# A change to a kernel

A Trainium2 kernel in raw Bass. Each change is traced through the code before it is run; then its result is given, and at the end why.

## The inputs

From the reference program:

~~~python
D_MODEL = 2048
BATCH = 1
SEQ = 512
DEPTH = 2
PLE_DIM = 256
HEAD_DIM = 128
NSA_HEADS = D_MODEL // 256
NSA_KV_GROUPS = 2
NSA_HPG = NSA_HEADS // NSA_KV_GROUPS
NSA_WIDTH = NSA_HEADS * HEAD_DIM
KV_W = NSA_KV_GROUPS * HEAD_DIM
CMP_LEN = 32
CMP_STRIDE = 16
SEL_BLOCK = 64
SEL_TOPK = 16
WINDOW = 512
Q_BLOCK = 128
HG_HEADS = D_MODEL // 256
HG_DK = 128
HG_DV = 128
HG_WIDTH = HG_HEADS * HG_DV
HG_CHUNK = 64
CONV_CH = D_MODEL
CONV_K = 31
N_EVEN = (DEPTH + 1) // 2
N_ODD = DEPTH // 2
DEEPNORM_ALPHA = (2.0 * DEPTH) ** 0.25
DEEPNORM_BETA = (8.0 * DEPTH) ** -0.25
LN_EPS = 1e-5
EVEN_SPLITS = (NSA_WIDTH, KV_W, KV_W, KV_W, KV_W, KV_W, KV_W, NSA_HEADS * 3, NSA_WIDTH,
               HG_HEADS * HG_DK, HG_HEADS * HG_DK, HG_WIDTH, HG_WIDTH)
EVEN_IN = sum(EVEN_SPLITS)
kernel_name = "hybrid_nsa_hgrn2_conformer_deepnorm"
_drawn_inputs = setup_inputs
def setup_inputs(seed: int = 0) -> dict:
    key = jax.random.key(seed)
    ks = jax.random.split(key, 24)
    def nrm(k, shape, scale):
        return jax.random.normal(k, shape, jnp.float32) * scale
    cw = CMP_LEN * HEAD_DIM
    return {
        'x': nrm(ks[0], (BATCH, SEQ, D_MODEL), 1.0),
        'p': nrm(ks[1], (DEPTH, BATCH, SEQ, PLE_DIM), 1.0),
        'ev_w_in': nrm(ks[2], (N_EVEN, D_MODEL, EVEN_IN), D_MODEL ** -0.5),
        'ev_cmp_pe_k': nrm(ks[3], (N_EVEN, CMP_LEN, HEAD_DIM), 0.1),
        'ev_cmp_w1_k': nrm(ks[4], (N_EVEN, cw, HEAD_DIM), cw ** -0.5),
        'ev_cmp_w2_k': nrm(ks[5], (N_EVEN, HEAD_DIM, HEAD_DIM), HEAD_DIM ** -0.5),
        'ev_cmp_pe_v': nrm(ks[6], (N_EVEN, CMP_LEN, HEAD_DIM), 0.1),
        'ev_cmp_w1_v': nrm(ks[7], (N_EVEN, cw, HEAD_DIM), cw ** -0.5),
        'ev_cmp_w2_v': nrm(ks[8], (N_EVEN, HEAD_DIM, HEAD_DIM), HEAD_DIM ** -0.5),
        'ev_hg_norm': 1.0 + nrm(ks[9], (N_EVEN, HG_WIDTH), 0.1),
        'hgrn_lb': nrm(ks[10], (N_EVEN, HG_HEADS * HG_DK), 1.0),
        'ev_w_out': nrm(ks[11], (N_EVEN, NSA_WIDTH + HG_WIDTH, D_MODEL),
                        (NSA_WIDTH + HG_WIDTH) ** -0.5 * DEEPNORM_BETA),
        'od_w_in': nrm(ks[12], (N_ODD, D_MODEL, 3 * CONV_CH), D_MODEL ** -0.5),
        'od_conv_w': nrm(ks[13], (N_ODD, CONV_K, CONV_CH), CONV_K ** -0.5),
        'od_conv_b': nrm(ks[14], (N_ODD, CONV_CH), 0.02),
        'od_ln_g': 1.0 + nrm(ks[15], (N_ODD, CONV_CH), 0.1),
        'od_ln_b': nrm(ks[16], (N_ODD, CONV_CH), 0.02),
        'od_w_out': nrm(ks[17], (N_ODD, CONV_CH, D_MODEL), CONV_CH ** -0.5 * DEEPNORM_BETA),
        'post_ln_g': 1.0 + nrm(ks[18], (DEPTH, D_MODEL), 0.1),
        'post_ln_b': nrm(ks[19], (DEPTH, D_MODEL), 0.02),
        'ple_w': nrm(ks[20], (DEPTH, PLE_DIM, D_MODEL), PLE_DIM ** -0.5),
        'ple_gate_w': nrm(ks[21], (DEPTH, D_MODEL, D_MODEL), D_MODEL ** -0.5),
    }
def setup_inputs(seed=0):
    import zlib
    import numpy as np
    out = dict(_drawn_inputs(seed))
    spreads = {}
    factors = {'ev_cmp_pe_k': 8.0,
     'ev_cmp_w1_k': 8.0,
     'ev_cmp_w2_k': 8.0,
     'ev_cmp_pe_v': 8.0,
     'ev_hg_norm': 4.736,
     'od_conv_b': 8.0,
     'od_ln_g': 3.973,
     'od_ln_b': 24.696}
    for name, (base, spread) in spreads.items():
        noise = np.random.default_rng([zlib.crc32(name.encode()), seed]).standard_normal(out[name].shape)
        drawn = base * np.exp(spread * noise) if base else spread * noise
        out[name] = __import__('jax').numpy.asarray(drawn.astype(out[name].dtype))
    for name, factor in factors.items():
        out[name] = (out[name] * factor).astype(out[name].dtype)
    return out
~~~

## The kernel

This version passes the check below. Parts that the changes do not touch are left out, as marked.

~~~python
import numpy as np
from contextlib import ExitStack
import concourse.bass as bass
from concourse import mybir
P = 128
T = 512
D = 2048
KC = D // P
NT = T // P
HEADS = 8
GROUPS = 2
HPG = HEADS // GROUPS
CMP_LEN, CMP_STRIDE = 32, 16
NCMP = T // CMP_STRIDE - 1
# ... lines 15 to 31 left out
W_TILES = 177
G_PLE = ((61, 85), (157, 181))
# ... lines 34 to 45 stand in the diff
C_CB = C_CG + KC
C_CBIAS = C_CB + KC
# ... lines 48 to 58 left out
def constants():
    t = np.arange(P)[:, None]
    slope = np.broadcast_to(2.0 ** (-8.0 * np.arange(1, HEADS + 1) / HEADS), (P, HEADS))
    seen = (t >= CMP_LEN - 1).astype(np.float32)
    x = np.arange(T)[None, :] - (T - P) - t
    dist = np.where(x <= 0, x, NEG)
    end = np.arange(NCMP) * CMP_STRIDE + CMP_LEN - 1
    tt = np.arange(NT)[None, :, None] * P + t[:, :, None]
    distc = np.where(end <= tt, end - tt, NEG).reshape(P, -1)
# ... lines 68 to 78 stand in the diff
    var_sum=1, ln_step=6, var=1, ln_log=1, ln_guess=1, diag_d=1, diag_r=1, mean_spread=1, dev_spread=1, less_mean=16, normed=16)
class Idx:
# ... lines 81 to 84 left out
    def half(self, off=0):
# ... lines 86 to 94 left out
def build(nc, xT, wall, w1, w2, pT, par_in, masks_in, out):
    F = mybir.dt.float32
    R = mybir.dt.float32r
# ... lines 98 to 101 left out
    x2_dram = nc.dram_tensor("x2_residual", [P, KC * T], F).ap()
    with ExitStack() as ctx:
        def sb(name, shape, dt=F):
            return ctx.enter_context(nc.sbuf_tensor(name, shape, dt))
        sems = {}
        def S(name):
            if name not in sems:
                sems[name] = ctx.enter_context(nc.semaphore(name))
            return sems[name]
        w_raw = sb("w_raw", [P, 2, D])
        w_hi = sb("w_hi", [P, 2, D], R)
        w_lo = sb("w_lo", [P, 2, D], R)
        a_hi = sb("a_hi", [P, KC, T], R)
        a_lo = sb("a_lo", [P, KC, T], R)
        Y = sb("Y", [P, KC * T])
        Z = sb("Z", [P, KC * T])
# ... lines 118 to 130 stand in the diff
        gates = sb("gates", [P, 3 * HEADS, NT])
        mx = sb("mx", [P, 12])
        nmx = sb("nmx", [P, 12])
        rsum = sb("rsum", [P, 12])
        rg = sb("rg", [P, 12])
        eglast = sb("eglast", [P, NT])
        stat = sb("stat", [P, 5 * NT])
        lb = sb("lb", [P, 4, HEADS])
        ident = par[:, C_ID:C_ID + P]
        def pcol(c, j):
            return par[:, ds(j + c, 1)] if not isinstance(j, int) else par[:, c + j:c + j + 1]
        def chunk(buf, j):
            return buf[:, ds(j * T, T)] if not isinstance(j, int) else buf[:, j * T:(j + 1) * T]
# ... lines 144 to 155 stand in the diff
        kpT = Z[:, ZU + 1792 + T:ZU + 1792 + 2 * T]
        gg = Z[:, ZU + 3072:ZU + 3584]
        vi = gg
        kk = Z[:, ZU + 3584:ZU + 4096]
        blk = [Z[:, ZU + n * CMP_LEN * HALF:ZU + (n + 1) * CMP_LEN * HALF].rearrange("p (l n) -> p l n", l=CMP_LEN) for n in range(2)]
        sg = tmp[:, 0:T]
        osb = tmp[:, T:2 * T]
# ... lines 163 to 171 stand in the diff
        p_raw0 = vT2 = tmp[:, 0:2 * T]
        gT = tmp[0:GATE_ROWS, 2 * T:3 * T]
        gel_k = tmp[:, 3 * T:3 * T + GROUPS * NCMP]
        gel_v = tmp[:, 3 * T + 64:3 * T + 64 + GROUPS * P]
        w2_sb = tmp[:, 3 * T + 320:3 * T + 320 + 2 * P]
        hidden = [tmp[:, 4 * T + 64 + n * P:4 * T + 64 + (n + 1) * P] for n in range(2)]
# ... lines 178 to 183 left out
        U = [tmp[:, n * UW:(n + 1) * UW] for n in range(2)]
# ... lines 185 to 188 left out
        p_raw1 = Z[:, 14 * T:16 * T]
        POFF = (0, 128, 384, 768)
        TOFF = (0, 512, 1024, 896)
        def prob_of(ti):
            return prob[:, POFF[ti]:POFF[ti] + (ti + 1) * P]
# ... lines 194 to 207 stand in the diff
            ins.then_inc(S(f"bank_free{g.slot}"), 1)
        def landed(w):
            return S(f"w_landed{w.slot}"), w.half(1) * 16
# ... lines 211 to 222 left out
        def _(sp):
            for q in range(4):
                at = slice(q * 4 * T, (q + 1) * 4 * T)
                sp.dma_start(w_raw[:, 0, quarter(q)], wall[0][:, quarter(q)]).then_inc(S(quarter_landed(0, q)), 16)
                sp.dma_start(Z[:, at], xT[:, at]).then_inc(S(f"x_landed{q}"), 16)
# ... lines 228 to 236 left out
        def _(pool):
# ... lines 238 to 245 left out
            def residual(layer):
                for n in range(4):
                    pool.wait_ge(S(f"act_split{layer}"), 4 * (n + 1))
                    src = (xT, x2_dram)[layer][:, n * 4 * T:(n + 1) * 4 * T]
# ... lines 250 to 255 left out
            def store(layer):
                dst = (x2_dram, out)[layer]
# ... lines 258 to 315 left out
        def _(pe):
            def mm(o, l, r, start=True, stop=True):
                return pe.matmul(o, l, r, start=start, stop=stop)
            def gemm(w, g):
# ... lines 320 to 322 left out
                for k in range(KC):
                    hi, lo = w_hi[:, w.slot, k * P:(k + 1) * P], w_lo[:, w.slot, k * P:(k + 1) * P]
# ... lines 325 to 328 left out
            def gate_gemm(w, g):
                pe.wait_ge(S("w_split"), w.n(1))
                pe.wait_ge(S(f"bank_free{g.slot}"), g.half())
                for half in range(2):
                    ts = slice(half * T // 2, (half + 1) * T // 2)
                    for k in range(KC):
                        both = w_hi[:, w.slot, k * P:(k + 1) * P]
# ... lines 336 to 338 left out
            def gemm_pair(w, g, acts, between=None, quarters=False):
                for k in range(KC + LAG):
                    for n, kn in ((0, k), (1, k - LAG)):
# ... lines 342 to 352 left out
                        hi, lo = w_hi[:, wn.slot, at], w_lo[:, wn.slot, at]
# ... lines 354 to 364 left out
            def ple_pack(layer, u, cs=range(8)):
                w = Idx(W_PLE[layer][u])
                for c in cs:
# ... lines 368 to 371 left out
                    pe.wait_ge(S(f"bank_free{g.slot}"), g.half())
                    o = G[g.slot][:, :]
                    for k in range(PLE_K):
                        at = (c * PLE_K + k) * P
                        hi, lo = w_hi[:, w.slot, at:at + P], w_lo[:, w.slot, at:at + P]
                        mm(o, hi, p_hi[:, k, :], k == 0, False)
# ... lines 378 to 384 stand in the diff
            gemms(2, 2, 4)
            for n in range(2):
# ... lines 387 to 389 left out
                for l in range(CMP_LEN):
                    rows = slice(l % 2 * HALF, (l % 2 + 1) * HALF)
# ... lines 392 to 419 left out
            def scores(g, keys, cmp_too, sem):
                for ti, bank, at in SCORES:
                    n = (ti + 1) * P
                    queries = qT[:, ti * P:(ti + 1) * P]
# ... lines 424 to 427 left out
                    if cmp_too:
                        bank, at = CMP_SCORES[ti]
                        last = mm(bank[:, at:at + NCMP], queries, kcT[g])
                last.then_inc(S(sem), 1)
            def turn_probs(cmp_too, sem):
                if cmp_too:
                    pe.transpose(TB[2][:, 256:384], probc, ident)
                for ti in range(NT):
                    for mj in range(ti + 1):
                        at = TOFF[mj] + (ti - mj) * P
                        last = pe.transpose(TB[at // T][:, at % T:at % T + P], prob_of(ti)[:, mj * P:(mj + 1) * P], ident)
                last.then_inc(S(sem), 1)
            def values(v, g, start, stop):
                for mj in range(NT):
                    n = T - mj * P
# ... lines 443 to 463 stand in the diff
                pe.wait_ge(S("vi_ready"), h)
                for c in range(NT - 1):
                    at = slice(c * P, (c + 1) * P)
# ... lines 467 to 473 stand in the diff
                    last = mm(TB[0][:, at], vi[:, at], AT[:, at], True, c == 0)
                    if c:
                        last = mm(TB[0][:, at], state[:, (c - 1) * P:c * P], qg[:, at], False, True)
                last.then_inc(S("o_done"), 1)
            def square_sums(h):
                pe.wait_ge(S("sq_split"), h)
                mm(X[1][:, :], ones_r[:, :], sq_hi[:, :], True, False)
                mm(X[1][:, :], ones_r[:, :], sq_lo[:, :], False, True).then_inc(S("ms_done"), 1)
            def head(h, g, first=False):
# ... lines 483 to 521 left out
                values(vw, g, False, True).then_inc(S("attn_done"), 1)
                if not first:
# ... lines 524 to 531 stand in the diff
                    at = slice(c * P, (c + 1) * P)
                    last = pe.transpose(TB[0][:, at], viT[:, at], ident)
                last.then_inc(S("vi_turned"), 1)
                pe.wait_ge(S("kpT_ready"), h + 1)
                for c in range(NT - 1):
                    at = slice(c * P, (c + 1) * P)
# ... lines 538 to 546 stand in the diff
                head(h, 0)
            with pe.Fori(HPG, HEADS) as h:
# ... lines 549 to 553 left out
            def last_square():
# ... lines 555 to 559 left out
            def shift(sem, n):
                pe.wait_ge(sem, n)
                mm(X[0][:, :], ones[:, :], ln_sum).then_inc(S("shift_done"), 1)
            def token_mean(n):
                pe.wait_ge(*after("shift_ready", n, 1))
                pe.wait_ge(*after("c_summed", n, KC))
                to_tokens(X[0], ln_sum).then_inc(S("mean_sum"), 1)
            def token_var(n, sqs):
                pe.wait_ge(*after("sq_summed", n, KC))
                to_tokens(TB[2], sqs).then_inc(S("var_sum"), 1)
            def spread_mean(n, diag):
                pe.wait_ge(*after("diag_d", n, 1))
                mm(X[1][:, :], ones[:, :], diag).then_inc(S("mean_spread"), 1)
            def spread_dev(n):
                pe.wait_ge(*after("diag_r", n, 1))
                mm(X[2][:, :], ones[:, :], diag_r).then_inc(S("dev_spread"), 1)
            def second_part(layer, between=None):
                w, g = W_OUT[layer], G_OUT[layer]
                gemm_pair(w, g, f"act_split{layer}", between)
                gemms(w + 2, g + 2, 6)
                gemm(Idx(w + 8), Idx(g + 8))
                shift(*after("half_summed", 2 * layer, KC // 2))
                gemms(w + 9, g + 9, 6)
                gemm(Idx(w + 15), Idx(g + 15))
                n = 2 * layer
                ple_pack(layer, 1, range(0, 2))
                token_mean(n)
                token_var(n, ln_sqs)
                ple_pack(layer, 1, range(2, 4))
                spread_mean(n, diag_d)
                ple_pack(layer, 1, range(4, 5))
                spread_dev(n)
                ple_pack(layer, 1, range(5, 8))
# ... lines 593 to 599 stand in the diff
            gemms(W_CONV + 20, G_CONV + 20, 22)
            token_mean(1)
# ... lines 602 to 610 left out
        def _(act):
# ... lines 612 to 628 left out
            for i in range(1, 13):
# ... lines 630 to 650 left out
                if i == 7:
                    act.wait_ge(S("hidden_summed"), 1)
                    f(gel_k, TB[0][:, 0:GROUPS * NCMP], ACT.Gelu_apprx_tanh).then_inc(S("gelu_done"), 1)
                    act.wait_ge(S("pads_set"), 2)
                    src = TB[1][:, 0:GROUPS * NCMP].rearrange("p (g n) -> p g n", g=GROUPS)
                    for g in range(GROUPS):
                        dst = gel_v[:, g * P:(g + 1) * P].rearrange("p (t n) -> p t n", t=NT)[:, :, 0:NCMP]
                        f(dst, src[:, g:g + 1, :].broadcast_to([P, NT, NCMP]), ACT.Gelu_apprx_tanh).then_inc(S("gelu_done"), 1)
            def prev_hz(h, hz):
                act.wait_ge(S("gemm_done"), hz.n(1))
                f(sg, G[hz.slot][:, :], ACT.Sigmoid).then_inc(S("sg_hz"), 1)
                act.wait_ge(S("vi_turned"), h)
                act.wait_ge(S("decay_q"), h)
                f(vi, TB[0][:, :], ACT.Copy).then_inc(S("vi_ready"), 1)
            def prev_square(h):
                act.wait_ge(S("o_done"), h)
                f(sq_h, TB[0][:, :], ACT.Square).then_inc(S("sq_ready"), 1)
                f(osb, TB[0][:, :], ACT.Copy).then_inc(S("o_copied"), 1)
                act.wait_ge(S("sq_ready"), h)
                f(sq_hi[:, :], sq_h, ACT.Copy).then_inc(S("sq_hi"), 1)
            def prev_rms(h):
# ... lines 672 to 674 left out
                f(rst_h, rst_h, ACT.Exp, scale=-0.5).then_inc(S("rms_inv"), 1)
            def head(h, first=False):
                w = [head_tile(h, k) for k in range(7)]
                def exps(tiles, o):
                    for ti in tiles:
# ... lines 680 to 688 stand in the diff
                    frees(f(gT, G[0][0:GATE_ROWS, :], ACT.Copy), Idx(12))
                else:
# ... lines 691 to 693 left out
                if not first:
                    act.wait_ge(S("level_done"), h * LEVELS)
                frees(f(qT, G[w[0].slot][:, :], ACT.Copy, scale=P ** -0.5), w[0])
                if first:
                    act.wait_ge(S("gates_turned"), 1)
                    f(gates[:, :, :], TB[2][:, 256:256 + 24 * NT].rearrange("p (t b) -> p b t", t=NT), ACT.Sigmoid).then_inc(
# ... lines 700 to 706 left out
                f(sg, G[w[1].slot][:, :], ACT.Sigmoid).then_inc(S("sg_nz"), 1)
# ... lines 708 to 711 left out
                for ti in range(NT):
                    f(probc31[:, ti, :], probc31[:, ti, :], ACT.Exp, bias=nmx[:, 4 + ti:5 + ti],
                      accum_out=rsum[:, 4 + ti:5 + ti]).then_inc(S("exps"), 1)
# ... lines 715 to 717 left out
                f(kk, G[w[2].slot][:, :], ACT.Sigmoid, scale=-1.0).then_inc(S("sg_not"), 1)
                frees(f(sg, G[w[2].slot][:, :], ACT.Sigmoid), w[2])
                act.wait_ge(S("turned_s"), h + 1)
                f(probT[:, 0:T], TB[0][:, :], ACT.Copy).then_inc(S("probT_a"), 1)
# ... lines 722 to 724 left out
                f(gg, sg, ACT.Ln).then_inc(S("logf"), 1)
                split(w[5])
                act.wait_ge(S("turned_w"), h + 1)
                f(probT[:, 0:T], TB[0][:, :], ACT.Copy).then_inc(S("probT_a"), 1)
# ... lines 729 to 736 stand in the diff
                act.wait_ge(S("gemm_done"), w[4].n(1))
                act.wait_ge(S("attn_done"), h + 1)
                frees(f(viT, G[w[4].slot][:, :], ACT.Copy), w[4])
                if not first:
                    act.wait_ge(S("y_hgrn"), h)
# ... lines 742 to 748 stand in the diff
                head(h)
            def ple_out(layer, u, c):
# ... lines 751 to 765 left out
            def square(n, c, dst, used):
                act.wait_ge(*after("centred", n, c + 1))
                if used is not None:
                    act.wait_ge(*after("sq_summed", n, used))
                f(dst, chunk(Y, c), ACT.Square).then_inc(S("squared"), 1)
# ... lines 771 to 776 left out
            def second_part(layer):
# ... lines 778 to 805 left out
                for j in range(KC):
                    act.wait_ge(*after("normed", n_ln, j + 1))
                    f(chunk(Y, j), chunk(Y, j), ACT.Identity, scale=pcol(C_LNG + KC * layer, j),
                      bias=pcol(C_LNB + KC * layer, j)).then_inc(S("x1_ready"), 1)
# ... lines 810 to 904 left out
        def _(dve):
# ... lines 906 to 916 left out
            def wait_alone(*waits):
                for sem, value in waits:
                    dve.wait_ge(S(sem), value)
                if not isinstance(value, int):
                    dve.sem_inc(S("passed"), 1)
# ... lines 922 to 926 left out
            dve.tensor_copy(ones_r[:, :], ones[:, :]).then_inc(S("ones_set"), 1)
# ... lines 928 to 942 left out
            for i in range(1, 13):
# ... lines 944 to 948 left out
                if i == 2:
                    p_low(p_raw0, 1)
                    raw = par[:, C_LBRAW:C_LBRAW + HEADS]
                    tt(lb[:, 0, :], raw, raw, ALU.subtract).then_inc(S("lb_step"), 1)
                if t.base < 4:
# ... lines 954 to 957 left out
                    if g == 0:
                        dve.memset(blk[n][:, :, GROUPS * NCMP:HALF], 0.0).then_inc(S("cmp_pads"), 1)
                    src = G[t.slot][:, :].rearrange("p (n l) -> p l n", l=CMP_STRIDE)
# ... lines 961 to 966 left out
                if i == 5:
                    dve.wait_ge(S("msk_landed"), 16)
                    dve.tensor_copy(msk[:, :], p_raw0[:, 0:MASKS]).then_inc(S("masks_ready"), 1)
# ... lines 970 to 974 left out
                    tt(lb[:, 2, :], lb[:, 1, :], lb[:, 1, :], ALU.subtract).then_inc(S("lb_step"), 1)
                    dve.wait_ge(S("lb_step"), 4)
# ... lines 977 to 982 stand in the diff
                if 10 <= i:
                    value_tile(i - 10)
            def prev_hz(h, hz):
                dve.wait_ge(S("kp_turned"), h)
                dve.tensor_copy(kp[:, 0:3 * P], TB[1][:, 0:3 * P]).then_inc(S("kp_ready"), 1)
                dve.wait_ge(S("sg_hz"), h)
                frees(tt(hz_s, G[hz.slot][:, :], sg, ALU.mult), hz)
            def prev_state(h):
                dve.wait_ge(S("sums_done"), h)
                dve.tensor_copy(state[:, 0:P], TB[2][:, 0:P]).then_inc(S("state_step"), 1)
                dve.wait_ge(S("state_step"), h * 2 - 1)
                stt(state[:, P:2 * P], state[:, 0:P], eglast[:, 1:2], TB[2][:, P:2 * P], op0=ALU.mult, op1=ALU.add).then_inc(
# ... lines 995 to 998 left out
            def split_square(h):
                dve.wait_ge(S("sq_hi"), h)
                tt(sq_lo[:, :], sq_h, sq_hi[:, :].bitcast(F), ALU.subtract).then_inc(S("sq_split"), 1)
            def prev_ms(h):
                dve.wait_ge(S("ms_done"), h)
                ts(rst_h, X[1][:, :], 1.0 / P, EPS, ALU.mult, ALU.add).then_inc(S("ms_ready"), 1)
# ... lines 1005 to 1009 left out
            def head(h, first=False):
                w = [head_tile(h, k) for k in range(7)]
                def logits(tiles, branch):
                    for ti, bank, at in SCORES:
                        n = (ti + 1) * P
                        m = 4 * branch + ti
                        dve.tensor_tensor_reduce(out=prob_of(ti), in0=bias[:, T - n:T], in1=bank[:, at:at + n], scale=1.0,
                                                 scalar=-3e38, op0=ALU.add, op1=ALU.max, accum_out=mx[:, m:m + 1]).then_inc(
                                                     S("logits"), 1)
                def normalise(branch_cols, n_exps, n_norms):
                    lo, hi = branch_cols[0][0], branch_cols[-1][0] + 4
                    dve.wait_ge(S("exps"), h * 12 + n_exps)
                    dve.reciprocal(rg[:, lo:hi], rsum[:, lo:hi]).then_inc(S("norms"), 1)
                    dve.wait_ge(S("norms"), h * 5 + n_norms)
                    for c, b in branch_cols:
                        gcol = gates[:, ds(h * 3 + b, 1), :].rearrange("p a t -> p (a t)") if not first else gates[:, b, :]
                        tt(rg[:, c:c + 4], rg[:, c:c + 4], gcol, ALU.mult).then_inc(S("norms"), 1)
                    dve.wait_ge(S("norms"), h * 5 + n_norms + len(branch_cols))
# ... lines 1028 to 1076 stand in the diff
                else:
                    prev_hz(h, before(w[5]))
# ... lines 1079 to 1087 left out
                ts(bias[:, 0:T], par[:, C_DIST:C_DIST + T], slope, None, ALU.mult).then_inc(S("bias_ready"), 1)
                ts(bias[:, T:], par[:, C_DISTC:C_DISTC + NT * NCMP], slope, None, ALU.mult).then_inc(S("bias_ready"), 1)
# ... lines 1090 to 1094 left out
                for ti, (bank, at) in enumerate(CMP_SCORES):
                    dve.tensor_tensor_reduce(out=probc31[:, ti, :], in0=bias[:, T + ti * NCMP:T + (ti + 1) * NCMP],
                                             in1=bank[:, at:at + NCMP], scale=1.0, scalar=-3e38,
                                             op0=ALU.add, op1=ALU.max, accum_out=mx[:, 4 + ti:5 + ti]).then_inc(S("logits"), 1)
                dve.wait_ge(S("logits"), h * 12 + 8)
                ts(nmx[:, 0:8], mx[:, 0:8], -1.0, None, ALU.mult).then_inc(S("neg_max"), 1)
# ... lines 1101 to 1108 left out
                ts(nmx[:, 8:12], mx[:, 8:12], -1.0, None, ALU.mult).then_inc(S("neg_max"), 1)
# ... lines 1110 to 1112 left out
                ts(sg, sg, omlb, lbh, ALU.mult, ALU.add).then_inc(S("f_step"), 1)
                dve.wait_ge(S("f_step"), h + 1)
                ts(sg, sg, LN_FLOOR, None, ALU.max).then_inc(S("f_ready"), 1)
                ts(kk, kk, omlb, None, ALU.mult).then_inc(S("k_ready"), 1)
                dve.tensor_copy(probT[:, T:2 * T], TB[1][:, :]).then_inc(S("probT_v"), 1)
                dve.tensor_copy(probT[:, 2 * T:2 * T + 256], TB[2][:, 0:256]).then_inc(S("probT_v"), 1)
                tt(probcT.rearrange("p (c t) -> p c t", c=NT), TB[2][:, 256:384].unsqueeze(1).broadcast_to([P, NT, P]),
                   par[:, C_TILE:C_TILE + NT].unsqueeze(2).broadcast_to([P, NT, P]), ALU.mult).then_inc(S("probT_v"), 1)
# ... lines 1121 to 1123 left out
                for ti in range(NT):
                    ts(prob_of(ti), prob_of(ti), rg[:, 8 + ti:9 + ti], None, ALU.mult).then_inc(S("probs"), 1)
# ... lines 1126 to 1131 left out
                dve.tensor_copy(probT[:, T:2 * T], TB[1][:, :]).then_inc(S("probT_v"), 1)
                dve.tensor_copy(probT[:, 2 * T:2 * T + 256], TB[2][:, 0:256]).then_inc(S("probT_v"), 1)
# ... lines 1134 to 1149 stand in the diff
                dve.wait_ge(S("attn_done"), h + 1)
                tt(chunk(Y, h), O[:, :], nz_s, ALU.mult).then_inc(S("y_attn"), 1)
# ... lines 1152 to 1175 stand in the diff
            prev_hz(HEADS, Idx(W_PLE[0][0] - 1))
            split(Idx(W_OUT[0]))
# ... lines 1178 to 1186 left out
            def centre(n, c):
                tt(chunk(Y, c), chunk(Y, c), c_shift if n == 1 else ln_shift, ALU.subtract).then_inc(S("centred"), 1)
# ... lines 1189 to 1228 left out
            def second_part(layer):
# ... lines 1230 to 1323 left out
            EVEN, ODD = TB[0][:, :], TB[1][:, :]
            def conv(j, k, i, u):
# ... lines 1326 to 1330 left out
                for n in range(CONV_K):
                    src, acc = U[u][:, n:n + T], (EVEN, ODD)[n % 2]
# ... lines 1333 to 1387 left out
def kernel(x, p, ev_w_in, ev_cmp_pe_k, ev_cmp_w1_k, ev_cmp_w2_k, ev_cmp_pe_v, ev_cmp_w1_v, ev_cmp_w2_v, ev_hg_norm,
# ... lines 1389 to 1393 left out
    at, parts = 0, {}
# ... lines 1395 to 1411 left out
    second = [np.concatenate([ple(n)[:1], out_w[n], ple(n)[1:], tiles(gate[n])]) for n in range(2)]
# ... lines 1413 to 1415 left out
    cols, masks = constants()
# ... lines 1417 to 1421 left out
    arrays = {
        "xT": chunks(np.asarray(x)[0].T),
        "wall": wall,
        "w1": np.stack([w1(ev_cmp_w1_k), w1(ev_cmp_w1_v)]),
        "w2": np.concatenate([np.asarray(ev_cmp_w2_k)[0], np.asarray(ev_cmp_w2_v)[0]], axis=1),
        "pT": np.stack([chunks(np.asarray(p)[n, 0].T) for n in range(2)]),
        "par": par,
# ... lines 1429 to 1435 stand in the diff
    r = run_bass_kernel_spmd(nc, [arrays], core_ids=[0])
    y = r.results[0]["out"]
    return np.ascontiguousarray(y.reshape(P, KC, T).transpose(2, 1, 0)).reshape(1, T, D)
~~~

## The check

Each version is built for the chip and then run in the instruction-level simulator with its race detector on. The run must end, and the outputs must be finite and agree with the reference within bounds. A version can fail by a data race, a semaphore race, a deadlock, NaN or inf, wrong values, a read of memory that it has not written, or a refusal by the build. The simulator fills memory that was never written with NaN and refuses most reads of bytes that still belong to an earlier tile.

## Change 1, to the kernel above

~~~diff
--- before.py
+++ after.py
@@ -34,12 +34,16 @@
 G_OUT = (69, 165)
 G_GATE = (93, 189)
 G_CONV = 109
-LEVEL_ROWS = (64, 96, 128, 128, 128, 128)
-HALVES = (64, 32, 16, 8, 4, 2, 1)
-LEVELS = 7
-COPIES = 8
+HALVES = (64, 32, 16, 8)
+LEVELS = 1 + len(HALVES)
+BLOCK = 32
+BLOCKS = 16
+NEAR = 8
+BANDS = tuple(range(NEAR))
+BAND_AT = tuple(sum(BLOCK // NEAR * (NEAR - m) for m in range(n)) for n in range(NEAR + 1))
+NEAR_COLS = BAND_AT[NEAR]
 HALF = P // 2
-MASKS = P + len(HALVES) * HALF
+MASKS = NEAR_COLS + BLOCK // 2
 C_LNG = 0
 C_LNB = C_LNG + 32
 C_CG = C_LNB + 32
@@ -68,11 +72,11 @@
     tile = np.arange(P)[:, None] // 32 == np.arange(NT)[None, :]
     cols = np.concatenate([slope, seen, np.eye(P), dist, distc, tile], axis=1).astype(np.float32)
     masks = np.zeros((P, MASKS), np.float32)
-    masks[:, :P] = np.eye(P)
-    s, u = np.arange(P)[:, None], np.arange(P)
-    for e, half in enumerate(HALVES):
-        second = u[u % (2 * half) >= half]
-        masks[:, P + e * HALF:P + (e + 1) * HALF] = (s // (2 * half) == second // (2 * half)) & (s % (2 * half) < half)
+    s, u = np.arange(P)[:, None] % BLOCK, np.arange(BLOCK)
+    for n in BANDS:
+        masks[:, BAND_AT[n]:BAND_AT[n + 1]] = s == u[u % NEAR >= n] - n
+    second = u[u % (2 * NEAR) >= NEAR]
+    masks[:, NEAR_COLS:] = (s // (2 * NEAR) == second // (2 * NEAR)) & (s % (2 * NEAR) < NEAR)
     return cols, masks
 LN_COUNTS = dict(
     half_summed=4, shift_done=1, shift_ready=1, sums_set=3, centred=16, c_summed=16, squared=16, sq_summed=16, mean_sum=1,
@@ -118,13 +122,14 @@
         tmp = sb("tmp", [P, 2688])
         par = sb("par", [P, NPAR])
         msk = sb("msk", [P, MASKS], U8)
+        ones_at = nc.sbuf_base
         ones = sb("ones", [P, P])
+        ones_r = nc.alloc_sbuf_tensor_at("ones_r", [P, P], R, offset=ones_at)
         p_hi = sb("p_hi", [P, PLE_K, T], R)
         p_lo = sb("p_lo", [P, PLE_K, T], R)
         bias = sb("bias", [P, T + NT * NCMP])
         kcs = sb("kcs", [P, GROUPS, NCMP + T])
-        ring_last = sb("ring_last", [P, T])
-        ones_r = sb("ones_r", [P, P], R)
+        qb = sb("qb", [P, BLOCKS, NEAR_COLS])
         sq_hi = sb("sq_hi", [P, T], R)
         sq_lo = sb("sq_lo", [P, T], R)
         vc4 = sb("vc4", [P, GROUPS, P])
@@ -144,12 +149,11 @@
         kwT, vs, vw = [[Z[:, (2 * n + g) * T:(2 * n + g + 1) * T] for g in range(GROUPS)] for n in range(1, 4)]
         kcT = [kcs[:, g, 0:NCMP] for g in range(GROUPS)]
         ksT = [kcs[:, g, NCMP:NCMP + T] for g in range(GROUPS)]
-        qp = Z[:, 0:NT * (P + HALF)].rearrange("p (c n) -> p c n", c=NT)
-        qq, pair = qp[:, :, 0:P], qp[:, :, P:P + HALF]
+        qq = qb[:, :, 0:BLOCK]
         ZU = 8 * T
         prob = Z[:, ZU:ZU + 1280]
         qT = Z[:, ZU + 1280:ZU + 1792]
-        ring = [Z[:, ZU + T * r:ZU + T * (r + 1)] for r in range(3)] + [ring_last[:, :]]
+        ring = [Z[:, ZU + T * r:ZU + T * (r + 1)] for r in range(3)] + [Z[:, T:2 * T]]
         kp = Z[:, ZU:ZU + T]
         probT = Z[:, ZU + 1792:ZU + 3072]
         viT = Z[:, ZU + 1792:ZU + 1792 + T]
@@ -163,9 +167,10 @@
         qg = tmp[:, 2 * T:3 * T]
         sq_h = rst_h = qg
         state = tmp[:, 3 * T:3 * T + 3 * P]
-        probcT = tmp[:, 4 * T:5 * T]
+        probcT = Z[:, 0:T]
         AT = tmp[:, 4 * T:5 * T]
         probc = tmp[:, 5 * T:5 * T + P]
+        near_sum = tmp[:, 3 * T + 3 * P:4 * T].rearrange("p (c n) -> p c n", c=NT)
         probc31 = probc.rearrange("p (t n) -> p t n", t=NT)[:, :, 0:NCMP]
         nz_s = Y[:, 7 * T:8 * T]
         hz_s = Y[:, 15 * T:16 * T]
@@ -194,14 +199,25 @@
         def pb(name):
             return ctx.enter_context(nc.psum_tensor(name, [P, T], F))
         G = [pb("G0"), pb("G1")]
-        X = [pb("X0"), pb("X1"), pb("X2")]
+        X12 = ctx.enter_context(nc.psum_tensor("X12", [P, 2 * T], F))
+        X = [pb("X0"), X12[:, 0:T], X12[:, T:2 * T]]
         TB = [pb("T0"), pb("T1"), pb("T2")]
         O = X[0]
-        NEAR_BANKS = (X[1], TB[2])
-        LEVEL_AT = (None, (X[2], 0), (X[2], 256), (X[0], 0), (X[0], 256), (X[1], 0), (X[1], 256))
-        LEVEL_BANK_DONE = (1, 3, 3, 5, 5, 7, 7)
+        near = X12[:, :].rearrange("p (c n) -> p c n", c=NT)[:, :, 0:NEAR_COLS]
+        LEVEL_OUT = (TB[2][:, 0:4 * HALF], X[0][:, 0:4 * BLOCK], X[0][:, 4 * BLOCK:4 * BLOCK + HALF],
+                     X[0][:, 4 * BLOCK + HALF:4 * BLOCK + 2 * HALF])
         SCORES = ((3, X[0], 0), (2, X[1], NCMP), (0, X[2], 288 + NCMP), (1, X[2], NCMP))
         CMP_SCORES = ((X[2], 288), (X[2], 0), (X[1], 0), (X[2], 448))
+        def tiled(buf, n):
+            return buf.rearrange("p (c b n) -> p c b n", c=NT, n=n)
+        def second_halves(buf, half):
+            if half == HALF:
+                return buf.rearrange("p (c b) n -> p c b n", c=NT)[:, :, 2:4, :]
+            if half == BLOCK:
+                return buf.rearrange("p (a s) n -> p a s n", s=2)[:, :, 1, :]
+            return buf.rearrange("p a (s n) -> p a s n", n=2 * half)[:, :, :, half:2 * half]
+        def blocked(buf):
+            return buf.rearrange("p (a n) -> p a n", n=BLOCK)
         def drained(g):
             return S(f"bank_free{g.slot}"), g.half(1)
         def frees(ins, g):
@@ -378,7 +394,7 @@
                         mm(o, hi, p_lo[:, k, :], False, False)
                         last = mm(o, lo, p_hi[:, k, :], False, k == PLE_K - 1)
                     last.then_inc(S("gemm_done" if c == 7 else "ple_done"), 1)
-            pe.wait_ge(S("ones_set"), 1)
+            pe.wait_ge(S("ones_set"), 2)
             for _ in range(WARM_UP):
                 mm(X[0][:, 0:P], ones[:, :], ones[:, :])
             gemm_pair(0, 0, "x_split", quarters=True)
@@ -443,21 +459,25 @@
                     last = mm(O[:, mj * P:T], v[g][:, mj * P:(mj + 1) * P], probT[:, TOFF[mj]:TOFF[mj] + n],
                               start and mj == 0, stop and mj == NT - 1)
                 return last
-            def level(h, l):
-                pe.wait_ge(S("level_ready"), h * LEVELS + l + 1)
+            def near_products(h):
+                pe.wait_ge(S("level_ready"), h * LEVELS + 1)
                 for c in range(NT):
-                    cs = slice(c * P, (c + 1) * P)
-                    if l == 0:
-                        at = c % 2 * (P + HALF)
-                        last = mm(NEAR_BANKS[c // 2][:, at:at + P + HALF], kk[:, cs], qp[:, c, :])
-                        continue
-                    bank, at = LEVEL_AT[l]
-                    e = l - 1
-                    half = HALVES[e]
-                    keys = ring[e % 4][:, cs]
-                    queries = keys.rearrange("p (b n) -> p b n", n=2 * half)[:, :, half:2 * half]
-                    rows = LEVEL_ROWS[e]
-                    last = mm(bank[0:rows, at + c * HALF:at + (c + 1) * HALF], keys[:, 0:rows], queries)
+                    for b in range(P // BLOCK):
+                        rows = slice(b * BLOCK, (b + 1) * BLOCK)
+                        keys = kk[:, c * P + b * BLOCK:c * P + (b + 1) * BLOCK]
+                        last = mm(near[rows, c, :], keys, qb[:, c * (P // BLOCK) + b, :])
+                last.then_inc(S("level_done"), 1)
+            def level(h, e):
+                pe.wait_ge(S("level_ready"), h * LEVELS + e + 2)
+                half = HALVES[e]
+                width = max(2 * half, BLOCK)
+                used = width - half
+                out = LEVEL_OUT[e].rearrange("p (c n) -> p c n", c=NT)
+                for c in range(NT):
+                    keys = ring[e][:, c * P:(c + 1) * P]
+                    for lo in range(0, P, width):
+                        queries = keys[:, lo:lo + width].rearrange("p (b n) -> p b n", n=2 * half)[:, :, half:2 * half]
+                        last = mm(out[lo:lo + used, c, :], keys[:, lo:lo + used], queries)
                 last.then_inc(S("level_done"), 1)
             def state_sums(h):
                 pe.wait_ge(S("kp_ready"), h)
@@ -467,7 +487,7 @@
                     last = mm(TB[2][:, at], kp[:, at], vi[:, at])
                 last.then_inc(S("sums_done"), 1)
             def hgrn_out(h):
-                pe.wait_ge(S("level_copied"), h * COPIES)
+                pe.wait_ge(S("level_copied"), h * 4)
                 pe.wait_ge(S("state_ready"), h)
                 for c in range(NT):
                     at = slice(c * P, (c + 1) * P)
@@ -524,8 +544,8 @@
                     pe.wait_ge(S("ms_ready"), h)
                 pe.wait_ge(S("k_ready"), h + 1)
                 pe.wait_ge(*drained(w[3]))
-                for l in range(3):
-                    level(h, l)
+                near_products(h)
+                level(h, 0)
                 gemm(w[5], w[5])
                 pe.wait_ge(*drained(w[4]))
                 for c in range(NT):
@@ -538,9 +558,8 @@
                     last = pe.transpose(TB[1][:, at], kpT[:, at], ident)
                 last.then_inc(S("kp_turned"), 1)
                 pe.wait_ge(S("y_attn"), h + 1)
-                pe.wait_ge(S("level_copied"), h * COPIES + 2)
-                for l in range(3, LEVELS):
-                    level(h, l)
+                for e in range(1, len(HALVES)):
+                    level(h, e)
             pe.wait_ge(S("par_landed"), 16)
             head(0, 0, first=True)
             with pe.Fori(1, HPG) as h:
@@ -593,7 +612,7 @@
                 w, g = W_GATE[layer], G_GATE[layer]
                 gemm_pair(w, g, f"x1_split{layer}")
                 gemms(w + 2, g + 2, KC - 2)
-            second_part(0, {2: last_square})
+            second_part(0, {4: last_square})
             gemm_pair(W_CONV, G_CONV, "x2_split")
             gemms(W_CONV + 2, G_CONV + 2, 18)
             shift(S("first_summed"), C_FIRST + 1)
@@ -680,9 +699,12 @@
                         f(prob_of(ti), prob_of(ti), ACT.Exp, bias=nmx[:, o + ti:o + ti + 1],
                           accum_out=rsum[:, o + ti:o + ti + 1]).then_inc(S("exps"), 1)
                 def decay(e):
-                    act.wait_ge(S("gap"), h * 13 + 2 * e + 3)
-                    buf = ring[e % 4] if e >= 0 else pair
-                    f(buf, buf, ACT.Exp).then_inc(S("decay"), 1)
+                    act.wait_ge(S("gap"), h * 15 + 2 * e + 9)
+                    f(ring[e], ring[e], ACT.Exp).then_inc(S("decay"), 1)
+                def decay_bands(lo, hi):
+                    act.wait_ge(S("gap"), h * 15 + hi - 1)
+                    cols = qb[:, :, BAND_AT[lo]:BAND_AT[hi]]
+                    f(cols, cols, ACT.Exp).then_inc(S("decay"), 1)
                 split(w[1])
                 if first:
                     act.wait_ge(S("gemm_done"), W_HEAD)
@@ -729,8 +751,9 @@
                 act.wait_ge(S("gemm_done"), w[3].n(1))
                 act.wait_ge(S("logf"), h + 1)
                 f(sg, G[w[3].slot][:, :], ACT.Sigmoid).then_inc(S("sg_hq"), 1)
-                for e in range(-1, 3):
-                    decay(e)
+                decay_bands(1, 3)
+                decay_bands(3, NEAR)
+                decay(0)
                 if not first:
                     prev_rms(h)
                 split(w[6])
@@ -742,7 +765,7 @@
                 f(qg, gg, ACT.Exp).then_inc(S("decay_q"), 1)
                 act.wait_ge(S("gap_k"), h + 1)
                 f(kpT[:, 0:3 * P], kpT[:, 0:3 * P], ACT.Exp).then_inc(S("decay_k"), 1)
-                for e in range(3, 6):
+                for e in range(1, len(HALVES)):
                     decay(e)
             head(0, first=True)
             with act.Fori(1, HEADS) as h:
@@ -977,6 +1000,7 @@
                     ts(lb[:, 3, :], lb[:, 2, :], -1.0, 1.0, ALU.mult, ALU.add).then_inc(S("lb_step"), 1)
                 if i == 8:
                     dve.wait_ge(S("cmp_done"), 1)
+                    dve.memset(AT, 0.0).then_inc(S("AT_zeroed"), 1)
                     dve.tensor_copy(kcs[:, :, 0:NCMP], X[2][:, 0:GROUPS * NCMP].rearrange("p (g n) -> p g n", g=GROUPS)).then_inc(
                         S("cmp_ready"), 1)
                     dve.tensor_copy(vc4[:, :, :].rearrange("p g d -> p (g d)"), TB[2][:, 0:GROUPS * P]).then_inc(S("cmp_ready"), 1)
@@ -1028,49 +1052,64 @@
                 def halves(e, buf):
                     v = buf.rearrange("p (b n) -> p b n", n=2 * HALVES[e])
                     return v[:, :, 0:HALVES[e]], v[:, :, HALVES[e]:2 * HALVES[e]]
-                def tiled(buf, n):
-                    return buf.rearrange("p (c b n) -> p c b n" if len(buf.shape) == 2 else "p c (b n) -> p c b n",
-                                         **(dict(c=NT, n=n) if len(buf.shape) == 2 else dict(n=n)))
-                def gap_pair():
-                    g = tiled(gg, 2)
-                    tt(pair, g[:, :, :, 1], g[:, :, :, 0], ALU.subtract).then_inc(S("gap"), 1)
-                def gate_pair():
-                    dve.wait_ge(S("decay"), h * LEVELS + 1)
-                    tt(pair, pair, tiled(qq, 2)[:, :, :, 1], ALU.mult).then_inc(S("level_ready"), 1)
+                def band(n):
+                    return qb[:, :, BAND_AT[n]:BAND_AT[n + 1]].rearrange("p a (s n) -> p a s n", s=BLOCK // NEAR)
+                def gap_bands():
+                    g = blocked(gg).rearrange("p a (s n) -> p a s n", n=NEAR)
+                    for n in BANDS[1:]:
+                        tt(band(n), g[:, :, :, n:NEAR], g[:, :, :, 0:NEAR - n], ALU.subtract).then_inc(S("gap"), 1)
+                def gate_bands():
+                    for n in BANDS[1:]:
+                        if n in (1, 3):
+                            dve.wait_ge(S("decay"), h * 6 + (1 if n == 1 else 2))
+                        last = tt(band(n), band(n), band(0)[:, :, :, n:NEAR], ALU.mult)
+                    last.then_inc(S("level_ready"), 1)
                 def gap(e):
                     g1, g2 = halves(e, gg)
-                    r1, r2 = halves(e, ring[e % 4])
+                    r1, r2 = halves(e, ring[e])
                     ref = g1[:, :, HALVES[e] - 1:HALVES[e]].broadcast_to(list(g1.shape))
                     tt(r1, ref, g1, ALU.subtract).then_inc(S("gap"), 1)
                     tt(r2, g2, ref, ALU.subtract).then_inc(S("gap"), 1)
                 def gate_level(e):
-                    dve.wait_ge(S("decay"), h * LEVELS + (e + 2))
-                    r1, _ = halves(e, ring[e % 4])
+                    dve.wait_ge(S("decay"), h * 6 + (e + 3))
+                    r1, _ = halves(e, ring[e])
                     k1, _ = halves(e, kk)
-                    r2, q2 = [tiled(b, 2 * HALVES[e])[:, :, :, HALVES[e]:2 * HALVES[e]] for b in (ring[e % 4], qq)]
+                    r2, q2 = second_halves(blocked(ring[e]), HALVES[e]), second_halves(qq, HALVES[e])
                     tt(r1, r1, k1, ALU.mult).then_inc(S("level_k"), 1)
                     tt(r2, r2, q2, ALU.mult).then_inc(S("level_ready"), 1)
+                def mask(lo, hi, n):
+                    m = msk[:, lo:hi].rearrange("p (a s n) -> p a s n", a=1, n=n)
+                    return m.broadcast_to([P, NT] + list(m.shape)[2:])
                 def take_near():
                     dve.wait_ge(S("level_done"), h * LEVELS + 1)
-                    mask = [msk[:, at:at + n].unsqueeze(1).broadcast_to([P, 2, n]) for at, n in ((0, P), (P + 6 * HALF, HALF))]
-                    both = [b[:, 0:2 * (P + HALF)].rearrange("p (c n) -> p c n", c=2) for b in NEAR_BANKS]
-                    for n, src in enumerate(both):
-                        last = tt(AT[:, n * 2 * P:(n + 1) * 2 * P].rearrange("p (c n) -> p c n", c=2), src[:, :, 0:P], mask[0], ALU.mult)
+                    sums = near_sum.rearrange("p c (s n) -> p c s n", n=NEAR)
+                    for n in BANDS:
+                        src = near[:, :, BAND_AT[n]:BAND_AT[n + 1]].rearrange("p c (s n) -> p c s n", n=NEAR - n)
+                        m = mask(BAND_AT[n], BAND_AT[n + 1], NEAR - n)
+                        if n == 0:
+                            last = tt(sums, src, m, ALU.mult)
+                        else:
+                            wait_alone(("near_copied", h * 9 + n))
+                            last = dve.copy_predicated(sums[:, :, :, n:NEAR], m, src)
+                        last.then_inc(S("near_copied"), 1)
+                def take_blocks(e):
+                    dve.wait_ge(S("level_done"), h * LEVELS + min(e, 1) * (LEVELS - 2) + 2)
+                    half = HALVES[e]
+                    src = LEVEL_OUT[e].rearrange("p (c n) -> p c n", c=NT)
+                    for lo in range(0, P, 2 * half):
+                        rows = slice(lo, lo + half)
+                        last = dve.tensor_copy(AT.rearrange("p (c n) -> p c n", c=NT)[rows, :, lo + half:lo + 2 * half], src[rows, :, :])
                     last.then_inc(S("level_copied"), 1)
-                    wait_alone(("level_copied", h * COPIES + 1))
-                    for n, src in enumerate(both):
-                        last = dve.copy_predicated(tiled(AT, 2)[:, 2 * n:2 * n + 2, :, 1], mask[1], src[:, :, P:P + HALF])
+                def take_last():
+                    wait_alone(("near_copied", h * 9 + NEAR))
+                    dst = near_sum.rearrange("p c (s n) -> p c s n", n=2 * NEAR)[:, :, :, NEAR:2 * NEAR]
+                    src = LEVEL_OUT[3].rearrange("p (c s n) -> p c s n", c=NT, n=NEAR)
+                    dve.copy_predicated(dst, mask(NEAR_COLS, MASKS, NEAR), src).then_inc(S("near_copied"), 1)
+                    wait_alone(("near_copied", h * 9 + NEAR + 1))
+                    for lo in range(0, P, BLOCK):
+                        rows = slice(lo, lo + BLOCK)
+                        last = dve.tensor_copy(AT.rearrange("p (c n) -> p c n", c=NT)[rows, :, lo:lo + BLOCK], near_sum[rows, :, :])
                     last.then_inc(S("level_copied"), 1)
-                def take_level(l):
-                    wait_alone(("level_copied", h * COPIES + l + 1), ("level_done", h * LEVELS + LEVEL_BANK_DONE[l]))
-                    rows = LEVEL_ROWS[l - 1]
-                    bank, at = LEVEL_AT[l]
-                    half = HALVES[l - 1]
-                    src = bank[:, at:at + NT * HALF].rearrange("p (c b n) -> p c b n", c=NT, n=half)
-                    m0 = P + (l - 1) * HALF
-                    m = msk[:, m0:m0 + HALF].rearrange("p (a b n) -> p a b n", a=1, n=half).broadcast_to([P, NT, HALF // half, half])
-                    dst = tiled(AT, 2 * half)[:, :, :, half:2 * half]
-                    dve.copy_predicated(dst[0:rows], m[0:rows], src[0:rows]).then_inc(S("level_copied"), 1)
                 split(w[1])
                 if first:
                     value_tile(3)
@@ -1134,16 +1173,14 @@
                 if not first:
                     prev_ms(h)
                 dve.wait_ge(S("scan"), h * 4 + 4)
-                gap_pair()
-                for e in range(3):
-                    gap(e)
+                gap_bands()
+                gap(0)
                 dve.wait_ge(S("sg_hq"), h + 1)
-                frees(tt(qq, *[b.rearrange("p (c n) -> p c n", c=NT) for b in (G[w[3].slot][:, :], sg)], ALU.mult), w[3])
+                frees(tt(qq, blocked(G[w[3].slot][:, :]), blocked(sg), ALU.mult), w[3])
                 dve.wait_ge(S("k_ready"), h + 1)
                 dve.wait_ge(*drained(w[3]))
-                gate_pair()
-                for e in range(3):
-                    gate_level(e)
+                gate_bands()
+                gate_level(0)
                 if not first:
                     prev_y(h)
                 split(w[6])
@@ -1152,24 +1189,21 @@
                 g3 = gg[:, 0:3 * P].rearrange("p (c t) -> p c t", c=NT - 1)
                 tt(kpT[:, 0:3 * P].rearrange("p (c t) -> p c t", c=NT - 1), g3[:, :, P - 1:P].broadcast_to([P, NT - 1, P]), g3,
                    ALU.subtract).then_inc(S("gap_k"), 1)
-                gap(3)
-                dve.wait_ge(S("level_done"), h * LEVELS + 3)
-                for e in range(4, 6):
+                for e in range(1, len(HALVES)):
                     gap(e)
                 dve.wait_ge(S("decay_q"), h + 1)
                 dve.tensor_copy(eglast[:, :], qg.rearrange("p (c t) -> p c t", c=NT)[:, :, P - 1]).then_inc(S("eglast"), 1)
                 dve.wait_ge(S("eglast"), h + 1)
-                q3 = qg.rearrange("p (c t) -> p c t", c=NT)
-                tt(q3, q3, qq, ALU.mult).then_inc(S("q_decayed"), 1)
+                tt(blocked(qg), blocked(qg), qq, ALU.mult).then_inc(S("q_decayed"), 1)
                 dve.wait_ge(S("decay_k"), h + 1)
                 tt(kpT[:, 0:3 * P], kpT[:, 0:3 * P], kk[:, 0:3 * P], ALU.mult).then_inc(S("kpT_ready"), 1)
+                for e in range(1, len(HALVES)):
+                    gate_level(e)
                 take_near()
-                for l in range(1, 3):
-                    take_level(l)
-                for e in range(3, 6):
-                    gate_level(e)
-                for l in range(3, LEVELS):
-                    take_level(l)
+                take_blocks(0)
+                take_blocks(1)
+                take_blocks(2)
+                take_last()
             head(0, first=True)
             with dve.Fori(1, HEADS) as h:
                 head(h)
@@ -1429,7 +1463,7 @@
         "masks": masks,
     }
     arrays = {n + "_in": np.ascontiguousarray(v) for n, v in arrays.items()}
-    nc = bacc.Bacc("TRN2", target_bir_lowering=False, num_devices=1, dynamic_dma_scratch_size=4096)
+    nc = bacc.Bacc("TRN2", target_bir_lowering=False, num_devices=1, dynamic_dma_scratch_size=1024)
     args = [nc.dram_tensor(n, v.shape, mybir.dt.from_np(v.dtype), kind="ExternalInput").ap() for n, v in arrays.items()]
     out = nc.dram_tensor("out", (P, KC * T), mybir.dt.float32, kind="ExternalOutput").ap()
     build(nc, *args, out)
~~~

### Trace

1. Hunks in order.
 - Constants: LEVELS becomes 5, NEAR_COLS = 4·(8+7+…+1) = 144, MASKS = 144 + 16 = 160.
 - Masks are rebuilt per 32-block.
 - `ones_r` aliases `ones`; `qb` is added and `ring_last` dropped.
 - `qq`, `ring[3]`, `probcT` and `near_sum` take new addresses.
 - X1 and X2 become slices of one tensor, X12; LEVEL_OUT is new.
 - PE: the `ones_set` wait becomes 2; `near_products` and `level` are rewritten; `hgrn_out` waits for 4 copies; `last_square` moves to key 4.
 - ACT: `decay_bands` and `decay`, with 15 gaps a head.
 - DVE: AT is zeroed once; bands, gates, `take_near`, `take_blocks` and `take_last` are new.
 - DMA scratch drops from 4096 to 1024.

2. Does `ones_r` get its bytes before use? `dve.tensor_copy(ones_r[:, :], ones[:, :])` increments `ones_set`, now copying onto the same bytes. PE waits for 2, so at least one more increment must exist in the lines left out around 922-926, presumably the memset's. The printed lines show no conflict. A wait for 2 is stricter than the old wait for 1.

3. Space: `qb` adds 16·144·4 = 9216 bytes. Removed are ring_last 2048, ones_r 512, msk 416 and scratch 3072, or 6048. Net growth is 3168 bytes. NPAR is in left-out lines, so the total cannot be formed.

4. Counts, head h.
 - `gap`: 7 from bands 1..7, 2 from gap(0), 6 from gap(1..3), total 15. `decay_bands(1,3)` waits 2, `(3,8)` waits 7, `decay(0)` waits 9, `decay(3)` waits 15.
 - `decay`: 2 + 1 + 3 = 6. `gate_bands` waits 1 and 2; `gate_level(0)` waits 3 and `gate_level(3)` waits 6.
 - `level_ready`: 1 + 1 + 3 = 5. near waits 1, level e waits e+2, and the last waits 5.
 - `level_done`: near 1, level 0 makes 2, the last 5. `take_blocks(0)` waits 2; e = 1 and e = 2 wait 5.
 - `near_copied`: 8 bands + 1 = 9. `level_copied`: three blocks plus `take_last` = 4, which is what `hgrn_out` expects.
 All agree.

5. Deadlock? PE sends near and level 0 on, then turns vi and kpT, then waits `y_attn` and levels 1..3. DVE performs `gate_level(1..3)` before its first wait on `level_done` in `take_near`. kpT_ready also precedes the gates on DVE. No cycle is printed.

6. PSUM shapes. `near[rows, c, :]` puts chunk c at column 256c of X12: chunks 0,1 in X1 and 2,3 in X2, each 144 wide, so none crosses a bank. Output rows start at 0, 32, 64, 96, matching the start partitions the Trainium skill permits for column tiles. Each matmul is a complete group, so clearing another's written bits costs nothing.
 Level 0: 64 rows by 64 columns of TB[2]. Level 1: rows 0:32 and 64:96, 32 columns a chunk in X0[0:128]. Level 2: rows lo:lo+16, 16 columns, X0[128:192]. Level 3: rows lo:lo+24, 16 columns, X0[192:256].

7. `take_last` reads all 128 partitions of LEVEL_OUT[3], though rows lo+24..lo+31 are not written by level 3. Is that an unwritten read? O = X[0], and `values` has written O[:, 0:512] across 128 partitions in the same head, before `y_attn`. The bytes are finite, and the mask is zero there since s%16 ≥ 8 for s = 24..31.

8. Overlap of X0 writers with readers: level 1..3 come after `pe.wait_ge(S("y_attn"), h + 1)`, so the O read is finished. X1 was last read for `prev_ms`, and PE waits `ms_ready` before near. TB[2] is rewritten by the next `state_sums`, which waits `kp_ready`; that copy lies behind all takes on DVE, whose queue the Trainium skill gives as strict FIFO. These close.

9. New SBUF places. `probcT` = Z[:, 0:512] and `ring[3]` = Z[:, 512:1024]; kwT, vs, vw start at 2T, and `qp` has left this area. `near_sum` is tmp 1920:2048, beyond state's end at 1920. AT is tmp 2048:2560; the memset at i == 8 follows `cmp_done`, after w2_sb (to 2112) and hidden (2112:2368) are consumed. No clash is printed.

10. Band contents. `band(0)` is columns 0:32 of each block, equal to `qq`. Band n has 4 segments of 8−n columns, holding q[u]·exp(g[u]−g[u−n]). `take_near` sets near_sum to the diagonal by multiplication, zero elsewhere, then lays in offsets 1..7 inside each 8-segment under masks, with a wait between consecutive writes. Thus near_sum covers only pairs inside an 8-segment.

11. Which pairs does each level cover within a 32-block? Level 3 (half 8) covers s in the first and u in the second 8 of a 16-group; `take_last` adds it to near_sum through `s // 16 == second // 16`. Level 2 (half 16) covers s in 0..15, u in 16..31, and goes straight into AT by `take_blocks(2)`: for lo = 0, `rows = slice(0, 16)`, destination columns 16:32. For lo = 32, rows 32:48, columns 48:64; last lo = 96, rows 96:112, columns 112:128.

12. Do those values survive to `hgrn_out`? The DVE order is `take_blocks(0)`, `take_blocks(1)`, `take_blocks(2)`, `take_last()`. The end of `take_last` loops lo = 0, 32, 64, 96 with `dve.tensor_copy(AT...[rows, :, lo:lo + BLOCK], near_sum[rows, :, :])`, rows lo:lo+32 and all 32 columns. For lo = 0 it writes AT rows 0:32, columns 0:32, which contains rows 0:16, columns 16:32.

13. Could near_sum hold the level 2 values there? Take s = 15, u = 16. Band 1 requires u%8 ≥ 1; 16%8 = 0, so no. The level 3 mask at second = 24..31 needs s//16 = 1; s = 15 gives 0. Column 16 is not in level 3's destination at all (8:16 and 24:32). The entry stays the zero from band 0. So the copy replaces all of level 2's sums with zeros, in every block, chunk and head.

14. Is that overwrite ordered, or is it a race? Between the two AT writes stand the predicated copy and a wait on its `near_copied` increment; that copy is behind `take_blocks(2)` on the strict FIFO queue. The order is fixed, and zeros always win. No line writes these cells again before `hgrn_out`, which reads AT after all four copies.

15. Size: token 16 loses its neighbour s = 15 and everything back to s = 0, and similarly the upper half of every 32-block. The nearest pairs are little decayed, so the o sums change by a large part; the RMS norm then rescales them into Y and the output. The values stay finite.

16. Weighing: counts, order, banks and operands hold in printed lines; space and the `sbuf_base` alias cannot be settled. The certain fault on every schedule is `take_last` wiping level 2. The run should end with finite, wrong outputs.

Verdict before the run: it gives wrong values (chance of passing: 5 in 100).

### Result

The version read memory that it had not written, or went out of bounds.

~~~text
RuntimeError: Attempt to read data for sbuf tensor ones (id: 16) accessed memory that's potentially conflicting with
  - ones_r_49 (line 127, 
~~~

## Trying a fix

The message, cut after "(line 127,", says that a read of sbuf tensor `ones` (id 16) met memory potentially conflicting with `ones_r_49`. Change 1 takes `ones_at = nc.sbuf_base`, places `ones` there, then places `ones_r` by offset on the same bytes. The DVE copy writes them under the second tensor, while `WARM_UP` reads them as `ones`. A repair can use one tensor for the constant without 512 more bytes. `ones_r` becomes that tensor, written only by the rounding copy; PE reads its F bitcast. The start value goes to `tmp` columns 2368 to 2495, past `hidden` and before AT's memset; unprinted views there are likely unused so early. No other printed tensor is placed by offset. Steps 12 to 14 also hold: `take_last` zeroes the level 2 sums, so `take_blocks(2)` must follow it, after a wait for the third `level_copied` increment.

~~~diff
--- before.py
+++ after.py
@@ -123,7 +123,6 @@
         par = sb("par", [P, NPAR])
         msk = sb("msk", [P, MASKS], U8)
-        ones_at = nc.sbuf_base
-        ones = sb("ones", [P, P])
-        ones_r = nc.alloc_sbuf_tensor_at("ones_r", [P, P], R, offset=ones_at)
+        ones = tmp[:, 4 * T + 320:4 * T + 320 + P]
+        ones_r = sb("ones_r", [P, P], R)
         p_hi = sb("p_hi", [P, PLE_K, T], R)
         p_lo = sb("p_lo", [P, PLE_K, T], R)
@@ -331,4 +330,5 @@
         @block.tensor
         def _(pe):
+            ones = ones_r[:, :].bitcast(F)
             def mm(o, l, r, start=True, stop=True):
                 return pe.matmul(o, l, r, start=start, stop=stop)
@@ -1203,6 +1203,7 @@
                 take_blocks(0)
                 take_blocks(1)
+                take_last()
+                wait_alone(("level_copied", h * 4 + 3))
                 take_blocks(2)
-                take_last()
             head(0, first=True)
             with dve.Fori(1, HEADS) as h:
~~~

Every PE read of the constant now names the tensor that the DVE copy wrote, and the wait for two `ones_set` increments orders it. SBUF use does not grow. The reordered `take_blocks(2)` still leaves four `level_copied` increments a head, and its cells survive. The main risks are a left-out use of `ones` outside PE, a left-out early use of the borrowed `tmp` columns, and a later fault in the new level code that the early stop hid. Chance of passing: 57 in 100.

The patched version produced NaN or inf.

~~~text
NonfiniteError: Z has 21504 nan elements, 37.5%
~~~

### A second try, on top of the first

The run shows that the conflict over `ones_r_49` is gone; the new fault is one that the first patch likely made. The message counts 21504 NaN elements in `Z` at 37.5%, so a read of 57344, or 128 partitions by 448 columns. In the level code only `gap_bands` fits: band 1 reads 16 x 4 x 7 = 448 columns of `gg`. The scans that fill `gg` lie in left-out DVE lines; they likely take the [P, P] `ones` as multiplier. The first patch gave PE the lasting constant and left DVE with `tmp` columns 2368 to 2495, which AT's memset zeroes and `take_blocks` and `take_last` later overwrite. The scans would then multiply by zeros or sums, and gates would overflow. A repair has to let DVE read `ones_r` too once its copy is issued, while the start value keeps its scratch place.

~~~diff
--- before.py
+++ after.py
@@ -123,5 +123,5 @@
         par = sb("par", [P, NPAR])
         msk = sb("msk", [P, MASKS], U8)
-        ones = tmp[:, 4 * T + 320:4 * T + 320 + P]
+        ones = first_ones = tmp[:, 4 * T + 320:4 * T + 320 + P]
         ones_r = sb("ones_r", [P, P], R)
         p_hi = sb("p_hi", [P, PLE_K, T], R)
@@ -927,4 +927,5 @@
         @block.vector
         def _(dve):
+            ones = first_ones
             tt, ts, stt = dve.tensor_tensor, dve.tensor_scalar, dve.scalar_tensor_tensor
             def split(w):
@@ -949,4 +950,5 @@
             dve.wait_ge(S("ones_set"), 1)
             dve.tensor_copy(ones_r[:, :], ones[:, :]).then_inc(S("ones_set"), 1)
+            ones = ones_r[:, :].bitcast(F)
             dve.memset(gel_v, 0.0).then_inc(S("pads_set"), 1)
             dve.memset(probc, 0.0).then_inc(S("pads_set"), 1)
~~~

The name `ones` in the DVE program now means the scratch columns up to the copy and the F view of `ones_r` afterwards, also inside its nested functions, which look the name up when called. So the scans would get a multiplier of 1 in every head. No count and no byte changes. The risk is that the scans do not use `ones`, or that a fault in the later level code is still hidden. Chance of passing: 77 in 100.

The patched version passed the check.

The pass confirms that one tensor, `ones_r`, can hold the constant without 512 more bytes; the patched version was not run on a chip. The patch removes the aliased name and the overwrite of the level 2 sums, and gives up nothing of the change but the named placement and the order of the takes. The reordered `take_blocks(2)` and its wait were in both runs and never tested alone. That the scans multiply by `ones` was a guess at left-out lines, though the pass fits it.

## Why change 1 failed

The check refuses most reads under one tensor's name of bytes that another tensor laid over them has written since; whether the values are equal is not what it asks. The cut message does not say which read of `ones` it refused. Before the change `ones` and `ones_r` were two allocations, so the rounding copy had bytes of its own. A bitcast is different: it reads the same tensor under another dtype, as `sq_hi[:, :].bitcast(F)` already did.

The NaN of the first try is not in the change; it came with that try's patch. A name that DVE code may read for the whole run cannot stand for scratch bytes that later belong to AT.

On a chip the copy would likely put 1.0 over 1.0, so this fault alone looks harmless there; not run. It is the checker that objects.

The trace in hindsight. Step 2 failed. It noticed that `ones_r` was "now copying onto the same bytes", asked only whether the semaphore count could be met, and wrote "The printed lines show no conflict". It took the ordering to be enough. The printed `mm(X[0][:, 0:P], ones[:, :], ones[:, :])` after the wait for 2, and `mm(X[0][:, :], ones[:, :], ln_sum)` in `shift`, still read the old name. Step 16 then set the alias aside as unsettled and forecast a run that ends with finite, wrong outputs; the run stopped at a refused read instead.

Steps 11 to 13 hold by the code: `take_last` overwrites the level 2 sums with zeros. The run stopped before showing it. The patched version does not have this fault: it calls `take_last()`, waits for `level_copied` at `h * 4 + 3`, and only then `take_blocks(2)`.

Step 14 ordered the two writes by the strict FIFO queue and the wait on the predicated copy between them; no run tests that. The patched version waits directly on `level_copied` between the two writes.

To carry over. When a change gives one SBUF range two tensor names, list every read under the old name after the first write under the new one. Correct order and equal values do not satisfy a checker that tracks which tensor owns the bytes. When a repair moves what a name stands for, list the readers of that name on every engine, left-out lines included.
